# A change to a kernel

A Trainium2 kernel in raw Bass. Each change is traced through the code before it is run; then its result is given, and at the end why.

## The inputs

From the reference program:

~~~python
D_MODEL = 1024
BATCH = 1
SEQ = 128
DEPTH = 2
DEC_BATCH = 1
DEC_SEQ = 512
PAST_LEN = 128
GRID_W = 64
ML_HEADS = 4
ML_HEAD_DIM = 128
ML_WIDTH = ML_HEADS * ML_HEAD_DIM
ML_CHUNK = 64
CV_WIDTH = 512
CV_TAPS = 3
NA_HEADS = 8
NA_HEAD_DIM = 64
NA_WIDTH = NA_HEADS * NA_HEAD_DIM
NA_WIN_ROWS = 8
NA_WIN_COLS = 16
NA_QBLOCK = 16
NA_KBAND = 32
N_BRANCH = 3
N_EXPERTS = 16
EC_CAPACITY_FACTOR = 2
MOE_FF = 1024
ROPE_BASE = 10000.0
NORM_EPS = 1e-6
PROJ_SIZES = (ML_WIDTH, ML_WIDTH, ML_WIDTH, ML_WIDTH, 2 * ML_HEADS, 2 * ML_HEADS,
              CV_WIDTH, CV_WIDTH, CV_WIDTH, NA_WIDTH, NA_WIDTH, NA_WIDTH, N_BRANCH * D_MODEL)
PROJ_WIDTH = sum(PROJ_SIZES)
kernel_name = 'hybrid_mlstm_conv_natten_ec_diffusion_step'
~~~

The reference program's inputs, by name, type and shape:

~~~text
x_prompt: float32 [1, 128, 1024]
x_sample: float32 [1, 512, 1024]
c: float32 [1, 1024]
cache_ctx_k: float32 [1, 2, 128, 8, 64]
cache_ctx_v: float32 [1, 2, 128, 8, 64]
state_mlstm_c: float32 [1, 2, 2, 4, 128, 128]
state_mlstm_n: float32 [1, 2, 2, 4, 128]
state_mlstm_m: float32 [1, 2, 2, 4]
c_ctx: float32 [1024]
ada_w: float32 [2, 1024, 6144]
ada_b: float32 [2, 6144]
norm1_g: float32 [2, 1024]
norm2_g: float32 [2, 1024]
w_in: float32 [2, 1024, 8208]
b_in: float32 [2, 8208]
ml_fbias: float32 [2, 2, 4]
ml_out_g: float32 [2, 512]
cv_w: float32 [2, 3, 512]
na_q_g: float32 [2, 64]
na_k_g: float32 [2, 64]
na_rpb: float32 [2, 8, 15, 31]
w_pa: float32 [2, 512, 1024]
w_pb: float32 [2, 512, 1024]
w_pc: float32 [2, 512, 1024]
w_o: float32 [2, 1024, 1024]
w_router: float32 [2, 1024, 16]
w_gate: float32 [2, 16, 1024, 1024]
w_up: float32 [2, 16, 1024, 1024]
w_down: float32 [2, 16, 1024, 1024]
~~~

## The kernel

This version passes the check below. Parts that the changes do not touch are left out, as marked.

~~~python
import concourse.bass as bass
from concourse import mybir
from contextlib import ExitStack
import numpy as np
F32 = mybir.dt.float32
F32R = mybir.dt.float32r
ALU = mybir.AluOpType
ACT = mybir.ActivationFunctionType
AX = mybir.AxisListType
P = 128
D = 1024
KD = D // P
DEPTH = 2
TP, TS = 128, 512
T = TP + TS
HALF = T // 2
NTILE = T // P
GRID = 64
ROWS = TS // GRID
HM = 4
HN, DN = 8, 64
WB = 512
KB = WB // P
NBLK, QB, KBAND = 4, 16, 32
NE, FF = 16, 1024
CAP_P, CAP_S = 2 * TP // NE, 2 * TS // NE
# ... lines 27 to 41 left out
Q_BV = 98
NPRM = Q_BV + 2 * WB
B_MQ, B_MK, B_MO, B_CB, B_CC, B_CH, B_NQ, B_NK, B_GT = 0, 4, 12, 16, 20, 24, 28, 32, 40
K_ID, K_ONE, K_BLK, K_ROT, K_COS, K_SIN = 0, 128, 256, 384, 512, 1024
K_TRI, K_IOTA, K_SEL = 1536, 1792, 1856
NCONST = 1858
NSLOT = 4
CHUNK = 2048
CC = CHUNK // KD
# ... lines 51 to 56 left out
R_CONV = R_NV + 2
R_MERGE = R_CONV + 6
R_O = R_MERGE + 18
R_EXP = R_O + 4
# ... lines 61 to 63 left out
SPLITS = list(range(R_MQ, R_MERGE)) + [R_MERGE + 3 * (g // 2) + 2 * (g % 2) for g in range(12)] \
    + list(range(R_O, R_O + 4))
MIX_SPLITS = len(SPLITS)
assert MIX_SPLITS % 2 == 0
RING_LAYER = R_EXP + FFN_CHUNKS
assert ADA_FIRST == 2 * NSLOT and FFN_CHUNKS % NW == 0
# ... lines 70 to 72 left out
def ring_slot(l, q):
    return (l * RING_LAYER + q) % NSLOT
def ring_uses(l, q):
    return (l * RING_LAYER + q) // NSLOT
# ... lines 77 to 79 left out
assert ada_of(3 * KD - 1)[-1] == len(ADA_ALL) - 1
class Signal:
    def __init__(self, sem, per_layer, unit=1):
        self.sem, self.per_layer, self.unit = sem, per_layer, unit
    def at(self, l, k):
        return self.sem, (l * self.per_layer + k) * self.unit
def step_program(nc, xT, cond, const, prm, rowp, biasT, ckT, cv, c0, ada_w, w_in, w_pa, w_pb, w_pc,
                 w_o, w_router, w_gate, w_up, w_down, yT, new_k, new_v, new_cn, new_m, nv_dram, x_dram):
    with ExitStack() as ctx:
        def sb(name, shape, dtype=F32):
            return ctx.enter_context(nc.sbuf_tensor(name, shape, dtype))
        def signal(name, per_layer, unit=1):
# ... lines 92 to 97 stand in the diff
        with nc.sbuf_tensor("x", [P, KD, T], F32) as x:
            pass
        h_hi = sb("h_hi", [P, KD, T], F32R)
        with nc.sbuf_tensor("h", [P, KD, T], F32) as h:
            pass
        with nc.sbuf_tensor("w_third", [P, 2, CHUNK], F32R) as w_third:
# ... lines 104 to 110 stand in the diff
        silu_c = sb("silu_c", [P, KD, 32])
        apar = sb("apar", [P, DEPTH, NADA])
        mod = sb("mod", [P, DEPTH, 48, 2])
# ... lines 114 to 125 left out
        ARENA, FF_REST = 21760, 1408
        arena_space = ExitStack()
        arena = arena_space.enter_context(nc.sbuf_tensor("arena", [P, ARENA], F32))
        arena_space.close()
        M_HI = 11520
        with ExitStack() as overlay:
# ... lines 132 to 137 stand in the diff
        xg_lo = sb("xg_lo", [P, KD, 4, CAP], F32R)
        act_hi = sb("act_hi", [P, KD, CAP], F32R)
        act_lo = sb("act_lo", [P, KD, CAP], F32R)
        pick_s = sb("pick_s", [P, NTILE - 1, 4, CAP_S], F32R)
        pick_p = sb("pick_p", [P, 4, 32], F32R)
        scat_s = sb("scat_s", [P, TS], F32R)
# ... lines 144 to 146 left out
        FF_AT = ARENA - FF_REST
        ps = ctx.enter_context(nc.psum_tensor("ps", [P, 8, 512], F32))
        def view(at, *shape, store=arena, size=ARENA):
            n = int(np.prod(shape))
            assert at + n <= size
            a = store[:, at:at + n]
            if len(shape) == 1:
                return a
            names = "abcd"[:len(shape)]
            return a.rearrange("p (%s) -> p %s" % (" ".join(names), " ".join(names)),
                               **{c: s for c, s in zip(names, shape)})
        ident = cst[:, K_ID:K_ID + P]
        ones = cst[:, K_ONE:K_ONE + P]
        blkones = cst[:, K_BLK:K_BLK + P]
        rotate = cst[:, K_ROT:K_ROT + P]
        cosT = cst[:, K_COS:K_COS + TS]
        sinT = cst[:, K_SIN:K_SIN + TS]
        iota = cst[:, K_IOTA:K_IOTA + CAP_S]
        def tri(d):
            return cst[:, K_TRI + d * P:K_TRI + (d + 1) * P]
# ... lines 167 to 170 left out
        select = cst[:, K_SEL:K_SEL + 2]
        ada_slot = view(7040, 2, CHUNK)
        assert 7040 + 2 * CHUNK <= M_HI
        Y_TOP = ARENA - KB * T
        y_ml = view(Y_TOP, KB, T)
        y_na = view(Y_TOP - KB * T, KB, T)
        y_cv = view(Y_TOP - 2 * KB * T, KB, T)
# ... lines 178 to 190 left out
        rope_tmp = view(W_AT + 2560, TS)
        vw = view(W_AT, 8, VX)
        ktok = rstd[:, 0:WB].rearrange("p (a b) -> p a b", a=HM)
        qi = view(W_AT + 4096, 2, TS)
# ... lines 195 to 199 left out
        assert H_AT + HM * NTILE + 8 <= Y_TOP
        h_ml = view(Y_TOP, HM, NTILE, P)
# ... lines 202 to 208 left out
        vband = view(11264, 2, 2, WB)
        probT = view(13312, 2, NKEY)
        att_tok = rstd[:, 0:WB]
        NA_C = 14080
        cks = view(NA_C, KB, P)
        cvs = view(NA_C + 512, WB)
        nvp = view(NA_C + 1024, WB)
        nvst = view(NA_C + 1536, 2, WB)
        assert NA_C + 2560 <= Y_TOP - KB * T
        cc_t = view(0, KB, T)
# ... lines 219 to 224 stand in the diff
        def ff(at, *shape):
            return view(at, *shape, store=arena_rest, size=FF_REST)
        scat_p = ff(0, TP)
# ... lines 228 to 241 left out
        slot_landed = [semaphore(f"slot{s}_landed") for s in range(NSLOT)]
        slot_used = [semaphore(f"slot{s}_used") for s in range(NSLOT)]
# ... lines 244 to 266 left out
        unit_full = signal("unit_full", 1)
# ... lines 268 to 305 left out
        yml_ready = signal("yml_ready", KB)
# ... lines 307 to 319 left out
        att_ps = signal("att_ps", 5)
        att_scaled = signal("att_scaled", 5)
        out_turned = signal("out_turned", 5)
# ... lines 323 to 329 stand in the diff
        tok_copied = signal("tok_copied", 10)
        logit_ps = signal("logit_ps", 1)
        logit_shift = signal("logit_shift", 1)
# ... lines 333 to 368 left out
        pool_passed = semaphore("pool_passed")
# ... lines 370 to 386 left out
        U_GATE, U_ADA, U_Y = [], {}, []
        for i in range(3 * KD):
# ... lines 389 to 391 left out
            U_Y.append(unit("dve", 1))
# ... lines 393 to 402 left out
        unit_full.per_layer = full_before[-1]
        act_emptied.per_layer = act_before[-1]
        dve_emptied.per_layer = dve_before[-1]
        def bank(u):
            return 2 * (u % 4)
        def filled(l, u):
            return unit_full.at(l, full_before[u] + 1)
# ... lines 410 to 428 left out
        def triple(c):
            return c // 3, slice(c % 3 * VX, c % 3 * VX + VX)
# ... lines 431 to 433 left out
        def ff_slot(l, g):
            return ring_slot(l, R_EXP + g)
        def ff_landed(l, g):
            return slot_landed[ff_slot(l, g)], (ring_uses(l, R_EXP + g) + 3) * 16
        def ff_lo_ready(l, g):
            return slot_used[ff_slot(l, g)], ring_uses(l, R_EXP + g) + 1
# ... lines 440 to 451 left out
        def _(sp):
            def load(l, q, src):
                s = ring_slot(l, q)
                if l == 0 and q < NSLOT:
                    sp.wait_ge(ada_ps, ADA_FIRST - NSLOT + q + 1)
                else:
                    sp.wait_ge(slot_used[s], ring_uses(l, q))
                n = src.shape[2]
                dst = ring[:, s, 0:src.shape[1] * n].rearrange("p (k n) -> p k n", n=n)
                sp.dma_start(dst, src).then_inc(slot_landed[s], 16)
            def rows_of(w, c, n=CC):
                return w.rearrange("(k p) n -> p k n", p=P)[:, :, c:c + n]
            sp.dma_start(cond_in[:, :, :], cond.rearrange("(k p) c -> p k c", p=P)).then_inc(cond_loaded, 16)
            for n in range(ADA_FIRST):
                if n >= NSLOT:
                    sp.wait_ge(ada_ps, n - NSLOT + 1)
                sp.dma_start(ring[:, n % NSLOT, :].rearrange("p (k n) -> p k n", n=CC),
                             rows_of(ada_w[0, :, :], CC * n)).then_inc(slot_landed[n % NSLOT], 16)
            for l in range(DEPTH):
# ... lines 471 to 479 left out
                for j in range(2):
                    for b, c in enumerate((C_CC, C_CH, C_CB)):
                        load(l, R_CONV + 3 * j + b, rows_of(win_l, c + CC * j))
                for b, w in enumerate((w_pa, w_pb, w_pc)):
                    for j in range(2):
                        first = R_MERGE + 6 * b + 3 * j
# ... lines 486 to 488 left out
                for j in range(4):
                    load(l, R_O + j, rows_of(w_o[l, :, :], CC * j))
                for e in range(NE):
                    for c, (w, kh, nh) in enumerate(expert_chunks):
# ... lines 493 to 495 left out
        def _(pool):
            def split(l, q0, count=2):
                first = SPLITS.index(q0)
                for si in range(first, first + count):
                    q, b = SPLITS[si], si % 2
                    s = ring_slot(l, q)
                    n = KD * GC if R_G <= q < R_G + 2 else CHUNK
                    pool.wait_ge(slot_landed[s], (ring_uses(l, q) + 3) * 16)
                    pool.wait_ge(hi_used[b], l * (MIX_SPLITS // 2) + si // 2 + 1)
                    pool.wait_ge(lo_used[b], l * (MIX_SPLITS // 2) + si // 2 + 1)
                    pool.sem_inc(pool_passed, 1)
                    pool.tensor_copy(w_hi[:, b, 0:n], ring[:, s, 0:n]).then_inc(hi_ready, 1)
# ... lines 508 to 513 stand in the diff
                if l:
                    pool.dma_start(x_dram, x[:, :, :]).then_inc(x_saved.sem, 16)
                pool.dma_start(par[:, :], prm[l, :, NADA:]).then_inc(params_in.sem, 16)
                pool.dma_start(rowpar[:, :], rowp[l, :, :]).then_inc(params_in.sem, 16)
# ... lines 518 to 523 stand in the diff
                split(l, R_MV)
                pool.wait_ge(*rows_ready.at(l, 1))
                pool.sem_inc(pool_passed, 1)
# ... lines 527 to 530 left out
                pool.sem_inc(pool_passed, 1)
                pool.dma_start(new_cn[l, :, :, :].rearrange("g d v -> d g v"), cout).then_inc(state_out.sem, 16)
                pool.wait_ge(*nd_ready.at(l, 2 * HM))
                pool.sem_inc(pool_passed, 1)
# ... lines 535 to 539 left out
                for t in range(NTILE):
                    pool.wait_ge(*nv_staged.at(l, t + 1))
                    pool.sem_inc(pool_passed, 1)
                    if t == 0:
                        pool.wait_ge(*head_normed.at(l, 8))
                        pool.sem_inc(pool_passed, 1)
# ... lines 546 to 553 left out
                pool.sem_inc(pool_passed, 1)
# ... lines 555 to 562 left out
                for n in (2, 3):
                    pool.wait_ge(*att_ps.at(l, n))
                    pool.sem_inc(pool_passed, 1)
                    band_load(n)
                split(l, R_CONV + 2, SPLITS.index(R_O) + 2 - SPLITS.index(R_CONV + 2))
                pool.wait_ge(*filled(l, U_WO - 1))
                if l:
                    pool.wait_ge(*x_saved.at(l - 1, 1))
                pool.sem_inc(pool_passed, 1)
                pool.dma_start(x[:, :, :], x_dram if l else xT.rearrange("(k p) t -> p k t", p=P))\
                    .then_inc(x_back.sem, 16)
                split(l, R_O + 2)
                for t in range(NTILE):
                    pool.wait_ge(*tok_copied.at(l, 2 * t + 2))
                    pool.tensor_tensor(tok_lo[:, t, :], h_tok[:, t, :], tok_hi[:, t, :].bitcast(F32),
                                       ALU.subtract).then_inc(tok_low.sem, 1)
# ... lines 579 to 581 left out
            pool.wait_ge(stored, 16)
            pool.wait_ge(*state_out.at(DEPTH - 1, 3))
            pool.wait_ge(*nv_stored[0].at(DEPTH - 1, 3))
# ... lines 585 to 600 stand in the diff
                    for k in range(nk):
                        last = pe.matmul(ps[:, bank(u) + half, 0:HALF], weights(k),
                                         acts(k)[:, half * HALF:(half + 1) * HALF],
                                         start=(k == 0), stop=(k == nk - 1))
                return last.then_inc(unit_full.sem, 1)
            def split_chunk(l, q, n=CC):
                si = SPLITS.index(q)
                s = ring_slot(l, q)
                pe.wait_ge(hi_ready, l * MIX_SPLITS + si + 1)
                pe.wait_ge(slot_used[s], ring_uses(l, q) + 1)
                return (si % 2,) + tuple(w[:, si % 2, 0:KD * n].rearrange("p (k n) -> p k n", n=n)
                                         for w in (w_hi, w_lo))
            def leave(b):
                pe.drain()
                pe.sem_inc(hi_used[b], 1)
                pe.sem_inc(lo_used[b], 1)
            def split_unit(l, u, hi, lo, f0, fresh=False, acts=(h_hi, h_lo)):
                free_unit(l, u)
                for half in range(2):
                    at = slice(half * HALF, (half + 1) * HALF)
                    for k in range(KD):
                        if fresh and half == 0:
                            pe.wait_ge(*h_split.at(l, k + 1))
                        for part, (w, a) in enumerate(((hi, acts[0]), (hi, acts[1]), (lo, acts[0]))):
                            last = pe.matmul(ps[:, bank(u) + half, 0:HALF], w[:, k, f0:f0 + P], a[:, k, at],
                                             start=(k == 0 and part == 0), stop=(k == KD - 1 and part == 2))
                return last.then_inc(unit_full.sem, 1)
# ... lines 628 to 633 left out
            def release(s):
                pe.drain()
                pe.sem_inc(slot_used[s], 1)
            def project_tokens(l, q, u0):
                two = {}
                for t, j in [(t, 0) for t in range(4)] + [(t, 1) for t in range(4)] + [(4, 0), (4, 1)]:
                    if j == 0:
                        free_unit(l, u0 + t)
# ... lines 642 to 644 left out
                    at = slice(t * P, (t + 1) * P)
                    for k in range(KD):
                        for part, (a, w) in enumerate(((h_hi, hi), (h_lo, hi), (h_hi, lo))):
                            last = pe.matmul(ps[:, bank(u0 + t), j * CC:(j + 1) * CC], a[:, k, at], w[:, k, :],
                                             start=(k == 0 and part == 0), stop=(k == KD - 1 and part == 2))
                    if j == 1:
                        last.then_inc(unit_full.sem, 1)
                for b, _, _ in two.values():
                    leave(b)
            def rope_rows(l, u0, src, first):
                for i in range(HM):
                    free_unit(l, u0 + i)
                    pe.wait_ge(*emptied(l, u0 - HM + i))
                    pe.matmul(ps[:, bank(u0 + i), :], rotate, src[:, i, TP:T], start=True, stop=True)\
                        .then_inc(unit_full.sem, 1)
            def head_sums(l, u0, n0, lhs, tmp):
                for i in range(KB):
                    pe.wait_ge(*sq_ready.at(l, n0 + i + 1))
                    tile_unit(l, u0 + i, lambda k: lhs, lambda k: tmp[:, i, :], 1)
            def turn_heads(l):
                for hd in range(HM):
                    pe.wait_ge(*h_scaled.at(l, hd + 1))
                    free_unit(l, U_TURN + hd)
                    b = bank(U_TURN + hd)
                    for t in range(NTILE):
                        last = pe.transpose(ps[:, b + t // 4, t % 4 * P:(t % 4 + 1) * P], h_ml[:, hd, t, :], ident)
                    last.then_inc(unit_full.sem, 1)
# ... lines 672 to 691 left out
            def ada_first():
                for n in range(ADA_FIRST):
                    s = n % NSLOT
                    pe.wait_ge(slot_landed[s], (n // NSLOT + 1) * 16)
# ... lines 696 to 790 left out
            def attention(l):
# ... lines 792 to 810 left out
                def turn(s, a):
                    if a >= 2:
                        pe.wait_ge(*act_turned.at(l, 2 * s + a - 1))
                    elif s:
                        pe.wait_ge(*dve_turned.at(l, 2 * (s - 1) + a + 1))
                        if a == 0 and s >= 3:
                            pe.wait_ge(*att_copied.at(l, (s - 1) // 2))
# ... lines 818 to 867 left out
                        turn_out(s // 2 - 1)
                turn_out(4)
            def convolution(l):
# ... lines 871 to 883 stand in the diff
                            for f in range(2):
                                dt = 4 * j + 2 * g + f
                                i = b * KD + dt
                                split_unit(l, U_GATE[i], hi, lo, f * P)
                                ada = ada_of(i) if l == 0 else ()
# ... lines 889 to 901 stand in the diff
                pe.wait_ge(*merged_ready.at(l, 24))
                for j in range(4):
                    b, hi, lo = split_chunk(l, R_O + j)
# ... lines 905 to 907 left out
            def route(l):
# ... lines 909 to 926 left out
                pe.sem_inc(pe_passed, 1)
# ... lines 928 to 931 left out
            def gather(l, quad, dt):
# ... lines 933 to 940 left out
                at = slice(dt * P, (dt + 1) * P)
                for t in range(1, NTILE):
                    for part, tok in enumerate((tok_hi, tok_lo)):
                        pe.matmul(out[:, :, 0:CAP_S], tok[:, t, at], pick_s[:, t - 1, :, :],
                                  start=(t == 1 and part == 0), stop=(t == NTILE - 1 and part == 1))
                for part, tok in enumerate((tok_hi, tok_lo)):
                    last = pe.matmul(out[:, :, CAP_S:CAP], tok[:, 0, at], pick_p[:, :, 0:CAP_P],
                                     start=(part == 0), stop=(part == 1))
# ... lines 949 to 1048 left out
            for b in range(2):
                pe.sem_inc(hi_used[b], 1)
                pe.sem_inc(lo_used[b], 1)
            pe.wait_ge(cond_ready, 1)
            pe.wait_ge(const_loaded, 16)
            for l in range(DEPTH):
# ... lines 1055 to 1070 left out
                pe.sem_inc(pe_passed, 1)
# ... lines 1072 to 1093 left out
                pe.wait_ge(*att_copied.at(l, 5))
# ... lines 1095 to 1114 left out
        def _(act):
            def gathered_hi(l, quad, dt):
                act.wait_ge(*gather_ps.at(l, KD * quad + dt + 1))
                act.activation(xg_hi[:, dt, :, :].rearrange("p e c -> p (e c)"),
                               ps[:, GATHER_BANK[dt], 0:4 * CAP], ACT.Copy).then_inc(xg_hi_ready.sem, 1)
# ... lines 1120 to 1126 left out
            def expert(l, e):
                quad, i = e // 4, e % 4
                for c in range(EXP_CHUNKS):
# ... lines 1130 to 1135 left out
                    act.activation(w_his[g % NW], ring[:, ff_slot(l, g), :], ACT.Copy).then_inc(ff_hi_ready.sem, 1)
# ... lines 1137 to 1143 left out
                    if c in (7, 10):
                        half = (c - 7) // 3
                        act.wait_ge(*actT_ps.at(l, 2 * e + half + 1))
                        act.activation(act_hi[:, 4 * half:4 * half + 4, :].rearrange("p f c -> p (f c)"),
                                       ps[:, 7, 0:4 * CAP], ACT.Copy).then_inc(actT_hi.sem, 1)
                    if c == 11 and i < 3:
                        act.wait_ge(*scat_ps.at(l, 3 * quad + i + 1))
                        if i == 1:
                            act.activation(scat_p, ps[:, 2, 0:TP], ACT.Copy).then_inc(scat_ready.sem, 1)
                        else:
                            act.activation(scat_s[:, :], ps[:, 2, :], ACT.Copy).then_inc(scat_ready.sem, 1)
# ... lines 1155 to 1181 left out
            def empty(l, u, out, bias, func=ACT.Identity, scale=1.0):
                act.wait_ge(*filled(l, u))
                return act.activation(cols(out), pair_ps(u), func, bias=bias, scale=scale)\
                    .then_inc(act_emptied.sem, 1)
            def empty_queries(l, u, out, bias):
                act.wait_ge(*filled(l, u))
# ... lines 1188 to 1198 left out
            def head_roots(l, u0, tmp, scale):
                for i in range(KB):
                    empty(l, u0 + i, tmp[:, i, :], eps[:, :], ACT.Sqrt, scale)
                    act.drain()
                    act.sem_inc(root_ready.sem, 1)
            def mlstm(l):
# ... lines 1205 to 1216 left out
                def copy_triples(out, banks):
                    flat = out.rearrange("p a b -> p (a b)")
                    for b, n in zip(banks, (3, 3, 2)):
                        at = 3 * VX * banks.index(b)
                        last = act.activation(flat[:, at:at + n * VX], ps[:, b, 0:n * VX], ACT.Copy)
                    return last
                def exponentials(s):
# ... lines 1224 to 1227 left out
                    act.activation(qi[:, s % 2, :], ps[:, 4 + d, :], ACT.Exp,
                                   bias=par[:, Q_M0 + d * HM + hd:Q_M0 + d * HM + hd + 1]).then_inc(qe_ready.sem, 1)
# ... lines 1230 to 1238 left out
                def copy_nums(s):
# ... lines 1240 to 1243 left out
                    act.activation(nums[hd % 2][:, 4 * d:4 * d + 4, :].rearrange("p (a b) c -> p a (b c)", a=2),
                                   ps[:, 6:8, 0:2 * VX], ACT.Copy).then_inc(num_copied.sem, 1)
                def squares(hd):
# ... lines 1247 to 1253 left out
                    for n, (i, t) in enumerate(tiles):
# ... lines 1255 to 1273 left out
            def attention(l):
# ... lines 1275 to 1283 left out
                def copy(s, a):
                    w = TP if asteps[s][0] is None else NKEY
                    act.wait_ge(*turned.at(l, 4 * s + a + 1))
                    act.activation(probT[:, a, 0:w], ps[:, 4 + a, 0:w], ACT.Copy).then_inc(act_turned.sem, 1)
                act.wait_ge(*head_normed.at(l, 8))
                act.wait_ge(*yml_ready.at(l, KB))
                bias_load(0)
                bias_load(1)
                for s in range(10):
# ... lines 1293 to 1295 left out
                    exp(s, 0)
                    exp(s, 1)
                    exp(s, 2)
# ... lines 1299 to 1304 stand in the diff
                act.dma_start(ada_slot[:, a % 2, :].rearrange("p (k n) -> p k n", n=CC),
                              ada_w[l, :, :].rearrange("(k p) n -> p k n", p=P)[:, :, CC * c:CC * (c + 1)])\
                    .then_inc(ada_landed[a % 2], 16)
            def ada_copy(n):
# ... lines 1309 to 1311 left out
                act.activation(mod_row(n), ps[:, ada_bank(n), 0:CC], ACT.Copy).then_inc(ada_copied, 1)
            act.dma_start(x[:, :, :], xT.rearrange("(k p) t -> p k t", p=P)).then_inc(x_loaded, 16)
            act.dma_start(cst[:, :], const).then_inc(const_loaded, 16)
# ... lines 1315 to 1318 left out
            for l in range(DEPTH):
# ... lines 1320 to 1341 left out
                act.activation(acol[:, :, :, :].rearrange("p a b c -> p (a b c)"), ps[:, 0, 0:80], ACT.Copy)
# ... lines 1343 to 1364 left out
                for i in range(KB):
                    empty(l, u_conv(i, 0), cc_t[:, i, :], bcol(B_CC + i))
                if l == 0:
# ... lines 1368 to 1374 stand in the diff
                    for n in ada_of(i) if l == 0 else ():
                        ada_copy(n)
                        if n + 2 < len(ADA_ALL):
# ... lines 1378 to 1384 left out
                for n in range(2 * NTILE):
                    t, half = n // 2, n % 2
                    act.wait_ge(*tok_ps.at(l, n + 1))
                    act.activation(tok_hi[:, t, half * 512:(half + 1) * 512], ps[:, 4 + n % 4, :], ACT.Copy)
                    act.activation(h_tok[:, t, half * 512:(half + 1) * 512], ps[:, 4 + n % 4, :], ACT.Copy)
                    act.drain()
                    act.sem_inc(tok_copied.sem, 1)
# ... lines 1392 to 1399 left out
        def _(dve):
# ... lines 1401 to 1406 left out
            def rope(l, u0, dst):
                for i in range(HM):
                    dve.wait_ge(*filled(l, u0 + i))
                    dve.tensor_tensor(rope_tmp, ps[:, bank(u0 + i), :], sinT, ALU.mult).then_inc(dve_emptied.sem, 1)
# ... lines 1411 to 1414 left out
            def gate_rows(l):
# ... lines 1416 to 1418 left out
                dve.wait_ge(*filled(l, U_G))
                dve.tensor_scalar(cols(row_ig[0:8, :]), ps[0:8, bank(U_G):bank(U_G) + 2, 0:HALF], rowpar[:, 0:1],
                                  None, ALU.add).then_inc(dve_emptied.sem, 1)
                b = bank(U_G + 1)
                dve.wait_ge(*filled(l, U_G + 1))
                dve.tensor_scalar(cols(row_lf[0:8, :]), ps[0:8, b:b + 2, 0:HALF], rbias[:, :], None, ALU.add)\
# ... lines 1425 to 1429 left out
                dve.scalar_tensor_tensor(row_lf[0:8, :], row_lf[0:8, :], 0.0, row_t[0:8, :], ALU.min, ALU.subtract)
                dve.drain()
                for d in range(2):
                    for g, (lo, hi) in enumerate(SEG):
                        order = slice(lo, hi) if d == 0 else (slice(hi - 1, lo - 1 if lo else None, -1))
# ... lines 1435 to 1439 left out
                for d in range(2):
                    dve.tensor_tensor(rowA[0:8, d, :], row_ig[0:8, :], rowB[0:8, d, :], ALU.subtract)
                dve.drain()
                for d in range(2):
                    last = dve.tensor_tensor(rowB[0:8, d, :], rowB[0:8, d, :], rowM[0:8, d, :], ALU.subtract)
# ... lines 1445 to 1538 left out
            def heads_out(l):
                for hd in range(HM):
                    u = U_TURN + hd
                    dve.wait_ge(*emptied(l, U_MO + hd))
                    dve.wait_ge(*filled(l, u))
                    for b, lo, hi in ((0, 0, 512), (1, 512, T)):
                        last = dve.scalar_tensor_tensor(y_ml[:, hd, lo:hi], ps[:, bank(u) + b, 0:hi - lo],
                                                        par[:, Q_OG + hd:Q_OG + hd + 1], sig_mo[:, hd, lo:hi],
# ... lines 1547 to 1549 left out
                    dve.sem_inc(yml_ready.sem, 1)
# ... lines 1551 to 1557 left out
            def add_row_bias(l, u, out, at):
                dve.wait_ge(*filled(l, u))
                return dve.tensor_tensor(out, ps[:, bank(u), :], par[:, Q_BV + at:Q_BV + at + WB], ALU.add)
            def attention(l):
                def maxima(s):
# ... lines 1563 to 1568 left out
                    for a in range(4):
                        dve.wait_ge(*score_ps.at(l, 4 * s + a + 1))
                        dve.sem_inc(dve_passed, 1)
# ... lines 1572 to 1592 left out
                def copy_out(nb):
                    dve.wait_ge(*out_turned.at(l, nb + 1))
                    src = ps[:, 4, :].rearrange("p (j q) -> p j q", j=KB)
                    if nb == 0:
                        last = dve.tensor_copy(y_na[:, :, 0:TP], src)
                    else:
                        n = nb - 1
                        for j in range(KB):
                            last = dve.tensor_copy(
                                y_na[:, j, TP:T].rearrange("p (r c) -> p r c", c=GRID)[:, :, n * QB:(n + 1) * QB],
                                src[:, j, :].rearrange("p (r c) -> p r c", c=QB))
                    last.then_inc(att_copied.sem, 1)
                maxima(0)
                for s in range(10):
# ... lines 1607 to 1610 left out
                    copy(s, 2)
                    copy(s, 3)
                    if s % 2 == 0 and s:
# ... lines 1614 to 1619 stand in the diff
                    dve.memset(u_pad[:, lo:lo + 1], 0.0)
                dve.memset(u_pad[:, TP + 1:TP + 2], 0.0)
                dve.memset(u_pad[:, T + 3:T + 4], 0.0)
                for j in range(2):
                    for f in range(2):
# ... lines 1625 to 1628 left out
                        dve.wait_ge(*filled(l, u))
                        dve.scalar_tensor_tensor(cols(ct), pair_ps(u), par[:, Q_BIN + B_CH + i:Q_BIN + B_CH + i + 1],
# ... lines 1631 to 1635 left out
                        for tap_at in range(3):
                            tap = par[:, Q_CW + 4 * tap_at + i:Q_CW + 4 * tap_at + i + 1]
# ... lines 1638 to 1645 left out
                    for f in range(2):
                        i = 2 * j + f
                        u = u_conv(i, 2)
                        dve.wait_ge(*filled(l, u))
                        dve.scalar_tensor_tensor(cols(y_cv[:, i, :]), pair_ps(u),
                                                 par[:, Q_BIN + B_CB + i:Q_BIN + B_CB + i + 1],
                                                 cols(conv_t[:, f, :]), ALU.add, ALU.mult)\
                            .then_inc(dve_emptied.sem, 1)
                    dve.drain()
                    dve.sem_inc(conv_done.sem, 2)
            def merge(l):
# ... lines 1657 to 1662 stand in the diff
                    dve.wait_ge(*filled(l, U_Y[i]))
                    out = merged[:, dt, :] if i < KD else prod_t
                    dve.tensor_tensor(cols(out), pair_ps(U_Y[i]), cols(gate_t[:, i % 2, :]), ALU.mult)\
# ... lines 1666 to 1670 left out
                    if i >= 2 * KD:
                        dve.tensor_copy(merged_hi[:, dt, :], merged[:, dt, :])
                        dve.drain()
                        dve.tensor_tensor(merged_lo[:, dt, :], merged[:, dt, :], merged_hi[:, dt, :].bitcast(F32),
                                          ALU.subtract)
                        dve.drain()
                    dve.sem_inc(merged_ready.sem, 1)
# ... lines 1678 to 1682 left out
            def mix_in(l):
                dve.wait_ge(*x_back.at(l, 1))
                for k in range(KD):
                    u = U_WO + k
                    b = bank(u)
                    dve.wait_ge(*filled(l, u))
                    for g, half, lo, hi in ((0, 0, 0, TP), (1, 0, TP, HALF), (1, 1, 0, HALF)):
                        t = half * HALF
# ... lines 1691 to 1695 left out
                dve.sem_inc(x_mixed.sem, KD)
            def route(l):
# ... lines 1698 to 1701 left out
                dve.tensor_tensor(aff[:, :, :], lg, smax[:, :, None].to_broadcast([P, NTILE, NE]), ALU.subtract)\
# ... lines 1703 to 1747 left out
            def gathered_lo(l, quad, dt):
                dve.wait_ge(*xg_hi_ready.at(l, KD * quad + dt + 1))
                dve.tensor_tensor(xg_lo[:, dt, :, :].rearrange("p e c -> p (e c)"),
                                  ps[:, GATHER_BANK[dt], 0:4 * CAP],
                                  xg_hi[:, dt, :, :].rearrange("p e c -> p (e c)").bitcast(F32),
                                  ALU.subtract).then_inc(xg_ready.sem, 1)
            def output_lows(l, e, half):
                rows, at = slice(64 * (e % 2), 64 * (e % 2) + CAP_S), slice(half * 512, (half + 1) * 512)
                dve.wait_ge(*y_hi_ready.at(l, 2 * e + half + 1))
                dve.tensor_tensor(y_lo[rows, at], ps[0:CAP_S, half, :], y_hi[rows, at].bitcast(F32),
                                  ALU.subtract).then_inc(y_lo_ready.sem, 1)
# ... lines 1759 to 1769 left out
            def expert(l, e):
                quad, i = e // 4, e % 4
                for c in range(EXP_CHUNKS):
# ... lines 1773 to 1777 left out
                    dve.tensor_tensor(w_los[g % NW], ring[:, s, :], w_his[g % NW].bitcast(F32),
                                      ALU.subtract).then_inc(slot_used[s], 1)
# ... lines 1780 to 1799 left out
                    if c in (7, 10):
                        half = (c - 7) // 3
                        dve.wait_ge(*actT_hi.at(l, 2 * e + half + 1))
                        at = slice(4 * half, 4 * half + 4)
                        dve.tensor_tensor(act_lo[:, at, :].rearrange("p f c -> p (f c)"), ps[:, 7, 0:4 * CAP],
                                          act_hi[:, at, :].rearrange("p f c -> p (f c)").bitcast(F32),
                                          ALU.subtract).then_inc(actT_ready.sem, 1)
# ... lines 1807 to 1830 left out
            for l in range(DEPTH):
# ... lines 1832 to 1840 left out
                dve.tensor_scalar(gq[:, :], par[:, Q_GQ:Q_GQ + 1], DN ** -0.5, None, ALU.mult)
                dve.drain()
                for k in range(KD):
# ... lines 1844 to 1849 stand in the diff
                for t in range(NTILE):
                    dve.wait_ge(*filled(l, U_MV + t))
                    dve.tensor_tensor(mvx[:, t, :, 0:P],
                                      ps[:, bank(U_MV + t), :].rearrange("p (h v) -> p h v", h=HM),
                                      par[:, Q_BV:Q_BV + WB].rearrange("p (h v) -> p h v", h=HM), ALU.add)\
                        .then_inc(dve_emptied.sem, 1)
                dve.memset(mvx[:, :, :, P:VX], 1.0)
                dve.tensor_copy(c0x[:, :, P], par[:, Q_N0:Q_N0 + 8])
# ... lines 1858 to 1861 left out
                for t in range(NTILE):
                    if t in (0, 2):
                        norm_heads(l, KB, nk, ml_tmp, lambda i: par[:, Q_GK:Q_GK + 1],
# ... lines 1865 to 1868 left out
                    add_row_bias(l, U_NV + t, out, WB).then_inc(dve_emptied.sem, 1)
                    dve.drain()
                    dve.sem_inc(nv_staged.sem, 1)
                for b in range(2):
                    dve.memset(bias_t[:, b, :, WINK:NKEY], 0.0)
# ... lines 1874 to 1879 stand in the diff
                route(l)
                picks(l, 0)
                for dt in range(KD):
# ... lines 1883 to 1891 left out
                dve.sem_inc(layer_x.sem, 1)
def constants():
    k = np.zeros((P, NCONST), np.float32)
# ... lines 1895 to 1898 left out
    half = 32
    freqs = (np.float32(10000.0) ** (-np.arange(half, dtype=np.float32) / np.float32(half))).astype(np.float32)
    t = np.arange(TS)
    for b, pos in enumerate(((t // GRID).astype(np.float32), (t % GRID).astype(np.float32))):
        ang = freqs[:, None] * pos[None, :]
        for s in range(2):
            at = 64 * b + 32 * s
            k[at:at + 32, K_COS:K_COS + TS] = np.cos(ang)
            k[at:at + 32, K_SIN:K_SIN + TS] = np.sin(ang)
# ... lines 1908 to 1916 left out
def kernel(**inputs):
# ... lines 1918 to 1932 left out
    prm = np.concatenate([
# ... lines 1934 to 1937 left out
        np.broadcast_to(b_in[:, None, C_MV:C_MV + WB], (DEPTH, P, WB)),
        np.broadcast_to(b_in[:, None, C_NV:C_NV + WB], (DEPTH, P, WB))], axis=2)
# ... lines 1940 to 1949 left out
    arrays = {
        "xT": xT, "cond": cond, "const": constants(), "prm": prm, "rowp": rowp, "biasT": biasT,
        "ckT": a["cache_ctx_k"][0].reshape(DEPTH, P, WB).transpose(0, 2, 1),
        "cv": a["cache_ctx_v"][0].reshape(DEPTH, P, WB),
# ... lines 1954 to 1976 left out
~~~

## The check

Each version is built for the chip and then run in the instruction-level simulator with its race detector on. The run must end, and the outputs must be finite and agree with the reference within bounds. A version can fail by a data race, a semaphore race, a deadlock, NaN or inf, wrong values, a read of memory that it has not written, or a refusal by the build. The simulator fills memory that was never written with NaN and refuses most reads of bytes that still belong to an earlier tile. The race detector takes semaphore waits and drains, with what follows from them, as order. Queue order serves between TensorE's matmuls and transposes, except in the row-tile case below; on another engine it does not order a compute instruction's write after an earlier compute instruction's read, whatever the distance. It also counts as data races, when nothing orders them, two engines on one PSUM bank and 32-partition quadrant, reads included; two matmuls from different row tiles of one tiling mode into one bank and quadrant; and two Pool instructions in which different Q7 cores both read or both write the same 16 partitions, the cores being counted from each operand's start partition. A wait on an engine's compute instruction covers its earlier compute instructions. Most reads of SBUF or PSUM bytes last written under another tensor's name are refused, padding included.

## Change 1, to the kernel above

~~~diff
--- before.py
+++ after.py
@@ -92,6 +92,8 @@
             return Signal(ctx.enter_context(nc.semaphore(name)), per_layer, unit)
         def semaphore(name):
             return ctx.enter_context(nc.semaphore(name))
+        with nc.sbuf_tensor("ring_r", [P, NSLOT, CHUNK], F32R) as ring_r:
+            pass
         ring = sb("ring", [P, NSLOT, CHUNK])
         w_hi = sb("w_hi", [P, 2, CHUNK], F32R)
         w_lo = sb("w_lo", [P, 2, CHUNK], F32R)
@@ -104,7 +106,11 @@
             with nc.sbuf_tensor("act_row", [P, 2, 512], F32) as act_row:
                 pass
         h_lo = sb("h_lo", [P, KD, T], F32R)
+        with nc.sbuf_tensor("cst_r", [P, NCONST], F32R) as cst_r:
+            pass
         cst = sb("cst", [P, NCONST])
+        with nc.sbuf_tensor("par_r", [P, NPRM], F32R) as par_r:
+            pass
         par = sb("par", [P, NPRM])
         rowpar = sb("rowpar", [8, 4])
         cond_in = sb("cond_in", [P, KD, 2])
@@ -132,6 +138,8 @@
             merged_lo = overlay.enter_context(nc.sbuf_tensor("merged_lo", [P, KD, T], F32R))
             overlay.enter_context(nc.sbuf_tensor("overlay_gap", [P, M_HI - KD * T], F32))
             merged_hi = overlay.enter_context(nc.sbuf_tensor("merged_hi", [P, KD, T], F32R))
+        with nc.sbuf_tensor("arena_r", [P, ARENA], F32R) as arena_r:
+            pass
         tok_hi = sb("tok_hi", [P, NTILE, D], F32R)
         tok_lo = sb("tok_lo", [P, NTILE, D], F32R)
         xg_hi = sb("xg_hi", [P, KD, 4, CAP], F32R)
@@ -219,6 +227,12 @@
         u_pad = view(2560, T + 4)
         conv_t = view(2560 + T + 4, 2, T)
         merged = view(0, KD, T)
+        branch_y = (y_ml, y_cv, y_na)
+        branch_hi = tuple(view(at, KB, T, store=arena_r) for at in (M_HI, Y_TOP, Y_TOP))
+        branch_lo = tuple(view(at, KB, T, store=arena_r) for at in (Y_TOP, Y_TOP - 2 * KB * T, Y_TOP - KB * T))
+        assert M_HI + KB * T <= Y_TOP - 2 * KB * T
+        wp_hi = tuple(a.rearrange("p (k n) -> p k n", k=2)
+                      for a in (par_r[:, Q_BV:Q_BV + 2 * WB], cst_r[:, K_COS:K_COS + 2 * WB]))
         prod_t = view(5120, T)
         gate_t = view(5120 + T, 2, T)
         assert 5120 + 3 * T <= 7040 and M_HI + KD * T <= Y_TOP - KB * T
@@ -323,7 +337,11 @@
         att_copied = signal("att_copied", 5)
         cc_ready = signal("cc_ready", KB)
         conv_done = signal("conv_done", KB)
-        gate_ready = signal("gate_ready", 24)
+        branch_hi_ready = signal("branch_hi_ready", 3 * KB)
+        branch_ready = signal("branch_ready", 3 * KB)
+        wp_ready = signal("wp_ready", 6)
+        wp_used = signal("wp_used", 6)
+        cos_back = signal("cos_back", 1, 16)
         merged_ready = signal("merged_ready", 24)
         x_mixed = signal("x_mixed", KD)
         tok_ps = signal("tok_ps", 10)
@@ -508,6 +526,23 @@
                     pool.drain()
                     pool.tensor_tensor(w_lo[:, b, 0:n], ring[:, s, 0:n], w_hi[:, b, 0:n].bitcast(F32),
                                        ALU.subtract).then_inc(slot_used[s], 1)
+                    if R_MERGE <= q < R_O and (q - R_MERGE) % 3 == 0:
+                        split_branch(l, (q - R_MERGE) // 3)
+            def split_branch(l, n):
+                q = R_MERGE + 3 * n + 1
+                s = ring_slot(l, q)
+                pool.wait_ge(slot_landed[s], (ring_uses(l, q) + 3) * 16)
+                if n or l:
+                    pool.wait_ge(*wp_used.at(l, n))
+                pool.sem_inc(pool_passed, 1)
+                w, w_r = (a[:, s, :].rearrange("p (k n) -> p k n", k=KB) for a in (ring, ring_r))
+                for i in range(2):
+                    pool.tensor_copy(wp_hi[i], w[:, 2 * i:2 * i + 2, :])
+                pool.drain()
+                for i in range(2):
+                    last = pool.tensor_tensor(w_r[:, 2 * i:2 * i + 2, :], w[:, 2 * i:2 * i + 2, :],
+                                              wp_hi[i].bitcast(F32), ALU.subtract)
+                last.then_inc(wp_ready.sem, 1)
             for l in range(DEPTH):
                 pool.dma_start(apar[:, l, :], prm[l, :, 0:NADA]).then_inc(apar_loaded, 16)
             for l in range(DEPTH):
@@ -518,6 +553,8 @@
                 pool.dma_start(wr[:, :, :], w_router[l, :, :].rearrange("(k p) e -> p k e", p=P))\
                     .then_inc(params_in.sem, 16)
                 pool.dma_start(c0x[:, :, 0:P], c0[l, :, :, :].rearrange("g d v -> d g v")).then_inc(params_in.sem, 16)
+                if l:
+                    pool.dma_start(cst[:, K_COS:K_COS + 2 * TS], const[:, K_COS:K_COS + 2 * TS]).then_inc(cos_back.sem, 16)
                 split(l, R_MQ)
                 split(l, R_G)
                 split(l, R_MK)
@@ -585,16 +622,28 @@
             pool.wait_ge(*newk_out.at(DEPTH - 1, 1))
         @block.tensor
         def _(pe):
-            def chunk(l, q, n):
-                s = ring_slot(l, q)
-                pe.wait_ge(slot_landed[s], (ring_uses(l, q) + 3) * 16)
-                return s, ring[:, s, :].rearrange("p (k n) -> p k n", n=n)
             def free_unit(l, u):
                 v = u - 4
                 while l and v >= 0 and units[v] == "ada":
                     v -= 4
                 if v >= 0:
                     pe.wait_ge(*emptied(l, v))
+            def branch_unit(l, b, i):
+                u = U_Y[i]
+                free_unit(l, u)
+                f = slice(i % 4 * P, (i % 4 + 1) * P)
+                q = R_MERGE + 3 * (2 * b + i % KD // 4) + 1
+                w_lows = ring_r[:, ring_slot(l, q), :].rearrange("p (k n) -> p k n", k=KB)
+                for half in range(2):
+                    at = slice(half * HALF, (half + 1) * HALF)
+                    for k in range(KB):
+                        if i % KD == 0 and half == 0:
+                            pe.wait_ge(*branch_ready.at(l, KB * b + k + 1))
+                        highs, lows = wp_hi[k // 2][:, k % 2, f], w_lows[:, k, f]
+                        for part, (w, y) in enumerate(((highs, branch_hi[b]), (highs, branch_lo[b]), (lows, branch_hi[b]))):
+                            last = pe.matmul(ps[:, bank(u) + half, 0:HALF], w, y[:, k, at],
+                                             start=(k == 0 and part == 0), stop=(k == KB - 1 and part == 2))
+                last.then_inc(unit_full.sem, 1)
             def tile_unit(l, u, weights, acts, nk):
                 free_unit(l, u)
                 for half in range(2):
@@ -871,13 +920,7 @@
                 for j in range(2):
                     project(l, R_CONV + 3 * j, [U_CV + 6 * j + v for v in range(6)])
             def merge(l):
-                for b, y in enumerate((y_ml, y_cv, y_na)):
-                    if b == 0:
-                        pe.wait_ge(*yml_ready.at(l, KB))
-                    if b == 1:
-                        pe.wait_ge(*conv_done.at(l, KB))
-                    if b == 2:
-                        pe.wait_ge(*att_copied.at(l, 5))
+                for b in range(3):
                     for j in range(2):
                         for g in range(2):
                             half, hi, lo = split_chunk(l, R_MERGE + 6 * b + 3 * j + 2 * g)
@@ -889,13 +932,13 @@
                                 for n in ada[:1]:
                                     ada_later(n)
                                 if dt % 4 == 0:
-                                    sp, wp = chunk(l, R_MERGE + 6 * b + 3 * j + 1, 512)
-                                tile_unit(l, U_Y[i], lambda k: wp[:, k, dt % 4 * P:(dt % 4 + 1) * P],
-                                          lambda k: y[:, k, :], KB)
+                                    pe.wait_ge(*wp_ready.at(l, 2 * b + j + 1))
+                                branch_unit(l, b, i)
                                 for n in ada[1:]:
                                     ada_later(n)
                             leave(half)
-                        release(sp)
+                        release(ring_slot(l, R_MERGE + 6 * b + 3 * j + 1))
+                        pe.sem_inc(wp_used.sem, 1)
                 if l == 0:
                     ada_turn(len(ADA_ALL) - 1)
             def mix_out(l):
@@ -1299,6 +1342,15 @@
                     copy(s, 0)
                     exp(s, 3)
                     copy(s, 1)
+            def branch_highs(l, b):
+                if b == 0:
+                    act.wait_ge(*att_copied.at(l, 5))
+                if b == 1:
+                    act.wait_ge(*conv_done.at(l, KB))
+                if b:
+                    act.wait_ge(*filled(l, U_Y[KD * b - 1]))
+                for k in range(KB):
+                    act.activation(branch_hi[b][:, k, :], branch_y[b][:, k, :], ACT.Copy).then_inc(branch_hi_ready.sem, 1)
             def ada_load(n):
                 l, c = ADA_ALL[n]
                 a = n - ADA_FIRST
@@ -1368,7 +1420,10 @@
                     act.wait_ge(*att_copied.at(l, 5))
                     for n in range(ADA_FIRST, ADA_FIRST + 2):
                         ada_load(n)
+                branch_highs(l, 0)
                 for i in range(3 * KD):
+                    if i in (KD, 2 * KD):
+                        branch_highs(l, i // KD)
                     if i >= 2:
                         act.wait_ge(*merged_ready.at(l, i - 1))
                     empty(l, U_GATE[i], gate_t[:, i % 2, :], bcol(B_GT + i), ACT.Sigmoid)
@@ -1614,6 +1669,11 @@
                         copy_out(s // 2 - 1)
                 scale(4)
                 copy_out(4)
+            def branch_lows(l, b):
+                for k in range(KB):
+                    dve.wait_ge(*branch_hi_ready.at(l, KB * b + k + 1))
+                    dve.tensor_tensor(branch_lo[b][:, k, :], branch_y[b][:, k, :], branch_hi[b][:, k, :].bitcast(F32),
+                                      ALU.subtract).then_inc(branch_ready.sem, 1)
             def convolution(l):
                 dve.wait_ge(*newk_out.at(l, 1))
                 for lo in (0, TP + 2):
@@ -1657,6 +1717,8 @@
                 for i in range(3 * KD):
                     dt = i % KD
                     ada = ada_of(i) if l == 0 else ()
+                    if i in (KD, 2 * KD):
+                        branch_lows(l, i // KD)
                     if ada and i:
                         mod_add(ada[0] - 1)
                     dve.wait_ge(*emptied(l, U_GATE[i]))
@@ -1844,6 +1906,8 @@
                     dve.wait_ge(*h_ready.at(l, k + 1))
                     dve.tensor_tensor(h_lo[:, k, :], h[:, k, :], h_hi[:, k, :].bitcast(F32), ALU.subtract)\
                         .then_inc(h_split.sem, 1)
+                if l:
+                    dve.wait_ge(*cos_back.at(l - 1, 1))
                 rope(l, U_RQ, mq)
                 gate_rows(l)
                 rope(l, U_RK, mk)
@@ -1874,6 +1938,7 @@
                 dve.drain()
                 attention(l)
                 convolution(l)
+                branch_lows(l, 0)
                 merge(l)
                 mix_in(l)
                 root_x(l, 1)
~~~

### Trace

1. Hunks in order.
- Aliases `ring_r`, `cst_r`, `par_r`, `arena_r` (F32R), each opened and closed just before or after its F32 twin.
- Views `branch_hi` (M_HI, Y_TOP, Y_TOP), `branch_lo` (Y_TOP, Y_TOP−2·KB·T, Y_TOP−KB·T) in `arena_r`; `wp_hi` over `par_r[:, Q_BV:]` and `cst_r[:, K_COS:]`.
- Signals: `gate_ready` goes; `branch_hi_ready`, `branch_ready`, `wp_ready`, `wp_used`, `cos_back` come.
- Pool: `split_branch` writes `wp_hi` and, in place, `ring_r`; for l=1 a DMA reloads `cst[:, K_COS:K_COS + 2 * TS]`.
- PE: `chunk` goes; `branch_unit` does three matmuls per k; `merge` drops three waits, waits on `wp_ready`, increments `wp_used`.
- ACT: `branch_highs`. DVE: `branch_lows`, and a `cos_back` wait before `rope`.

2. Addresses in elements: KB·T = 2560, Y_TOP = 19200. y_ml 19200–21760, y_na 16640–19200, y_cv 14080–16640. `branch_hi[0]` is 11520–14080; the assert gives 14080 ≤ 14080. `wp_hi[0]` is 98–1122 = NPRM. `wp_hi[1]` is 512–1536, exactly cosT and sinT, below K_TRI. `arena_r` opens after the overlay closes, at the same stack top as `arena`. The aliases are freed at once, so the space total does not grow.

3. Semaphore counts. `split_branch(l, n)` fires after q = R_MERGE + 3n, n = 0..5: six `wp_ready` increments. PE waits `wp_ready.at(l, 2b+j+1)`: 1, 3 (b=1, j=0), 6. `wp_used` rises once per (b, j). Pool waits `wp_used.at(l, n)`: l=0, n=1 → 1; l=1, n=0 → 6; l=1, n=5 → 11. `cos_back.at(0, 1)` = 16, one DMA. `branch_ready` rises 4 per branch, PE waits KB·b+k+1 up to 12. Each signal has one incrementing engine, and on it only compute instructions (`branch_hi_ready`, `branch_ready`, `wp_ready`), only `sem_inc` (`wp_used`) or a single DMA (`cos_back`), so each value is met by one increment.

4. Can Pool and PE block each other in the merge? Pool order: split(R_MERGE), split_branch(0), split(R_MERGE+2), split(R_MERGE+3), split_branch(1). split_branch(1) needs `wp_used` 1, given after `release` at the end of j=0, which needs only chunks R_MERGE, +1, +2, all issued earlier by Pool. SP loads R_MERGE+4 into the slot of R_MERGE, freed by Pool's subtract; R_MERGE+5 takes the slot of R_MERGE+1, freed by PE's `release`. `slot_used` keeps one increment per use. The chain moves forward.

5. ACT, DVE and PE around `branch_highs`. b=0: ACT waits `att_copied` 5, DVE runs `branch_lows(l, 0)` after `convolution`, and PE needs it only in `merge`, after its conv projections. At i=8: ACT waits `filled(U_Y[7])`, which needs `branch_ready` 4 and free units from i ≤ 6; DVE at i=8 waits for ACT's highs, and U_Y[8] waits on DVE. U_GATE[8] is emptied by ACT after the highs. No cycle forms.

6. Overwrites in the arena.
- `branch_hi[0]` overlaps `vband` and `probT` (11264–14080). ACT waits `att_copied` 5, which follows `out_turned` 5 on PE and with it the PE attention reads. The last `probT` writes are ACT's own or DVE's before `copy_out(4)`; ACT's were read by PE under semaphores before `out_turned`.
- The read of y_ml on ACT is covered by `act.wait_ge(*yml_ready.at(l, KB))` in `attention`.
- `branch_lo[0]` overwrites y_ml in place after ACT's read of the same k (`branch_hi_ready`).
- `branch_hi[1]` overwrites `branch_lo[0]`: `filled(U_Y[7])` covers PE's reads, and PE had waited on `branch_ready` 1..4. `branch_hi[2]` likewise with `filled(U_Y[15])`.
- `merged_hi` spans 11520–16640, over `branch_hi[0]` and `branch_lo[1]`; it is first written at i=16 after `filled(U_Y[16])`, later on PE than every branch-0 and branch-1 matmul. Branch 2 lies at 16640 and above.

7. Names. Each byte read as `arena_r` was last written as `arena_r`; y_cv and y_na are read as `arena` before their in-place overwrite. `w` is read as `ring` after the DMA wrote it, `w_lows` as `ring_r` after Pool wrote it. `par[:, Q_BV:]` is rewritten by the `params_in` DMA each layer, and cosT/sinT by the `cos_back` DMA. In layer 1 the arena range 16640–21760 is left under `arena_r`; y_ml and y_na are written again by the printed lines before use, and the writers of `h_ml` and some users of other views there are left out. Operands: all matmul inputs are F32R in SBUF; Pool touches no PSUM and its operands all start at partition 0.

8. Is `wp_hi` written after the last F32 readers? DVE reads `par[:, Q_BV:]` in `add_row_bias` up to `nv_staged` 5, and Pool waits `nv_staged.at(l, t + 1)` for t = 0..4 before the merge splits. That wait follows `dve.drain()` and comes after both `rope` calls, so cosT/sinT reads are covered too.

9. Are the layer-1 reloads ordered after PE's last read of `wp_hi`? Pool's layer 0 passes `filled(l, U_WO - 1)` and split(R_O+2), whose `hi_used` wait follows a PE `leave` with a drain in `mix_out`, after `merge`. Both DMAs come later on Pool. DVE reads cosT only after `cos_back` 16.

10. Pool neighbours inside `split_branch`. Copies write `wp_hi[i]`, then `pool.drain()`, then the subtracts read them: closed by the drain. The next call's copies overwrite `wp_hi` after the previous subtracts read it; the order runs `wp_ready` (last subtract, covering the first) → PE → `wp_used` → Pool's wait. For l=0, n=0 no earlier subtract exists. The subtract overwrites the slot the copies read: the drain again. The two subtracts touch disjoint halves of the slot. SP's next load into the slot waits on `slot_used` from PE's `release`, downstream of `wp_ready`.

11. Removed waits. `yml_ready`, `conv_done`, `att_copied` on PE move to ACT and return through `branch_hi_ready` and `branch_ready`. The `slot_landed` wait of `chunk` moves to Pool with the same value. `att_copied` 5 is still waited on PE before the merge. `gate_ready` has no use among the printed lines, and the diff removes none.

12. DVE neighbours. `branch_lows` reads y_cv written by DVE, drained before `conv_done`; y_na is ordered through `att_copied` → ACT → `branch_hi_ready`. At b=2 ACT's read of y_na rests on the b=0 wait. PSUM use of U_Y keeps bank, `free_unit` and one `unit_full` increment; `start` is set once per bank. Values: hi·hi + hi·lo + lo·hi, with k → `wp_hi[k // 2][:, k % 2]` matching the copy of rows 2i..2i+1, and columns `i % 4 * P` as before.

13. Weighing. No printed line leaves an unordered access, a cycle or a stale name. The riskiest new access is Pool's overwrite of cosT/sinT and `par[:, Q_BV:]` through `wp_hi`, closed by `pool.wait_ge(*nv_staged.at(l, t + 1))` and `wp_used`, with the restore closed by `cos_back`. The remaining doubt lies in left-out layer-1 readers of bytes now named `arena_r`. The forecast is a pass.

Verdict before the run: it passes the check (chance of passing: 66 in 100).

### Result

The version passed the check. It also gave the right result on a Trainium2 chip.

## Why change 1 passed

A near version read memory that it had not written, or went out of bounds:

~~~text
RuntimeError: Attempt to read data for sbuf tensor par (id: 19) accessed memory that's potentially conflicting with
  - par_r (line 112, 
~~~

From that version to this one:

~~~diff
--- before.py
+++ after.py
@@ -234,6 +234,4 @@
         wp_hi = tuple(a.rearrange("p (k n) -> p k n", k=2)
                       for a in (par_r[:, Q_BV:Q_BV + 2 * WB], cst_r[:, K_COS:K_COS + 2 * WB]))
-        wp_hi_f = tuple(a.rearrange("p (k n) -> p k n", k=2)
-                        for a in (par[:, Q_BV:Q_BV + 2 * WB], cst[:, K_COS:K_COS + 2 * WB]))
         prod_t = view(5120, T)
         gate_t = view(5120 + T, 2, T)
@@ -543,6 +541,6 @@
                 pool.drain()
                 for i in range(2):
-                    last = pool.tensor_tensor(w_r[:, 2 * i:2 * i + 2, :], w[:, 2 * i:2 * i + 2, :], wp_hi_f[i],
-                                              ALU.subtract)
+                    last = pool.tensor_tensor(w_r[:, 2 * i:2 * i + 2, :], w[:, 2 * i:2 * i + 2, :],
+                                              wp_hi[i].bitcast(F32), ALU.subtract)
                 last.then_inc(wp_ready.sem, 1)
             for l in range(DEPTH):
~~~

The change keeps the high parts of the branch weights in borrowed space: `wp_hi` lies over `par_r[:, Q_BV:Q_BV + 2 * WB]` and `cst_r[:, K_COS:K_COS + 2 * WB]`, F32R aliases of `par` and `cst`. `pool.tensor_copy(wp_hi[i], w[:, 2 * i:2 * i + 2, :])` writes those bytes under the names `par_r` and `cst_r`. The deciding rule is the check's own, repeated by the message: most reads of bytes last written under another tensor's name are refused.

The easiest place to break it is the subtract after `pool.drain()`, which needs the highs as F32. The passing line reads `wp_hi[i].bitcast(F32)`: the dtype changes, the name stays `par_r` or `cst_r`. The near version read `wp_hi_f[i]`, built on `par` and `cst`, and the message names that pair: a read of `par` conflicting with `par_r`. At i = 0 the operand is the `par` view, which agrees with the message; the `cst` view at i = 1 would likely be refused too (not run). Addresses and drain are the same in both versions, so that fault is likely one of naming only; the near version on a chip is not run.

The ordinary reads of `par[:, Q_BV:...]` also stand in the passing kernel. The `params_in` DMA rewrites `par` under its own name each layer, and the `cos_back` DMA does so for cosT and sinT at the start of layer 1.

The trace in hindsight. One sentence of step 7 is false: the arena range 16640–21760 is not all left under `arena_r` in layer 1. The tensors from `tok_hi` on are allocated over the freed arena, so `pick_s`, `pick_p` and `scat_s` lie at 16640–18304 (with CAP = CAP_S + CAP_P = 80), and the expert phase of layer 0 writes there under their own names after the merge, as the ACT copy into `scat_s` shows. Step 7 decided it: it followed the last writer's name for `arena_r`, `ring_r`, `par` and cosT/sinT. It never tested the name of Pool's subtract operand `wp_hi[i].bitcast(F32)`, the line that the near version broke; step 10 treated that read for order only. Step 6 (DVE's `probT` writes, the PE chain to `out_turned`), step 9 (the `leave` in `mix_out`) and step 11 (`gate_ready` unused) rested partly on left-out lines. The pass settles these for the check, along with the doubt of step 13 about layer-1 readers of bytes left under `arena_r`.

To carry over. When a change lays an F32R alias over an F32 tensor, check each read for the name that last wrote those bytes: read them through the alias, with `.bitcast(F32)` where the read needs them as F32, and read the original name only after something has rewritten it under that name.
